# A change to a kernel

A Trainium2 kernel in raw Bass. Each change is traced through the code before it is run; then its result is given, and at the end why.

## The inputs

From the reference program:

~~~python
D_MODEL = 1024
BATCH = 1
SEQ = 512
DEPTH = 2
HEAD_DIM = 64
FOURIER_WIDTH = D_MODEL // 4
FOURIER_CH = HEAD_DIM
N_FOURIER_GROUPS = FOURIER_WIDTH // FOURIER_CH
ATTN_WIDTH = D_MODEL // 2
N_Q_HEADS = ATTN_WIDTH // HEAD_DIM
N_KV_HEADS = 2
KV_WIDTH = N_KV_HEADS * HEAD_DIM
MEM_WIDTH = D_MODEL // 4
N_MEM_HEADS = MEM_WIDTH // HEAD_DIM
N_MEM = 256
MIX_WIDTH = FOURIER_WIDTH + ATTN_WIDTH + MEM_WIDTH
IN_WIDTH = FOURIER_WIDTH + ATTN_WIDTH + 2 * KV_WIDTH + MEM_WIDTH
WINDOW = 128
BLOCK = 128
ROPE_THETA = 10000.0
D_FF = -(-8 * D_MODEL // (3 * 256)) * 256
EPS = 1e-6
NEG_INF = -1e30
D_FF_2 = 2816
NORM_EPS = 1e-6
LRU_WIDTH = 512
LRU_HEADS = 8
LRU_HEAD_DIM = LRU_WIDTH // LRU_HEADS
LRU_CONV_WIDTH = 4
LRU_C = 8.0
MLA_HEADS = 8
QK_NOPE_DIM = 64
QK_ROPE_DIM = 32
V_HEAD_DIM = 64
Q_LORA_RANK = 384
KV_LORA_RANK = 256
Q_BLOCK = 128
CONV_CH = 512
CONV_WIDTH = 31
N_BRANCH = 3
IN_A = 2 * LRU_WIDTH
IN_B = Q_LORA_RANK + KV_LORA_RANK + QK_ROPE_DIM
def setup_inputs(seed=0):
    out = dict(first_inputs(seed))
    for name, value in second_inputs(seed + 1).items():
        if name != "x":
            out[name + "_2"] = value
    return out
def setup_inputs(seed=0):
    import zlib
    import numpy as np
    out = dict(_drawn_inputs(seed))
    spreads = {}
    factors = {'sink': 8.0,
     'ffn1_norm_2': 8.0,
     'mix_norm_2': 4.463,
     'lru_conv_b_2': 2.886,
     'lru_b_gate_2': 25.369,
     'q_norm_2': 8.0,
     'kv_norm_2': 8.0,
     'conv_dw_b_2': 20.977,
     'conv_ln_g_2': 64.0,
     'conv_ln_b_2': 64.0,
     'conv_b_out_2': 47.665,
     'ffn2_norm_2': 8.0,
     'final_norm_2': 21.48,
     'b_in_2': 2.826}
    for name, (base, spread) in spreads.items():
        noise = np.random.default_rng([zlib.crc32(name.encode()), seed]).standard_normal(out[name].shape)
        drawn = base * np.exp(spread * noise) if base else spread * noise
        out[name] = __import__('jax').numpy.asarray(drawn.astype(out[name].dtype))
    for name, factor in factors.items():
        out[name] = (out[name] * factor).astype(out[name].dtype)
    return out
~~~

## The kernel

This version passes the check below. Parts that the changes do not touch are left out, as marked.

~~~python
from contextlib import ExitStack
import numpy as np
import concourse.bass as bass
from concourse import mybir
F32 = mybir.dt.float32
F32R = mybir.dt.float32r
I32 = mybir.dt.int32
ALU = mybir.AluOpType
ACT = mybir.ActivationFunctionType
P = 128
DEPTH = 2
SEQ = 512
D = 1024
DC = D // P
TC = SEQ // P
# ... lines 16 to 90 left out
    before = np.where(i[None, :] >= i[:, None], 0.0, MASKED)
# ... lines 92 to 119 left out
    def one(self, name, by=1):
        self.n[name] = self.n.get(name, 0) + by
        return by
# ... lines 123 to 127 left out
    def next(self, name, by=1):
        self.one(name, by)
        return self.now(name)
# ... lines 131 to 153 left out
SEVEN_ORDER = [(v - (name == "P3"), name) for v in range(N_SEVEN + 1)
               for name in ("P1", "P7", "P3", "P6", "P4", "P2", "P5")
               if (v < N_SEVEN or name == "P3") and (v or name != "P3")]
SEVEN_AT = {key: n + 1 for n, key in enumerate(SEVEN_ORDER)}
N_PRODUCTS = len(SEVEN_ORDER)
COPY_AT = {key: n + 1 for n, key in enumerate(key for key in SEVEN_ORDER if key[1] not in ("P4", "P2"))}
LAST_USE = ("P1", "P1", "P7", "P7", "P6", "P6", "P4", "P4", "P2", "P5", "P3")
# ... lines 161 to 167 left out
def two_blocks(nc, t, out):
# ... lines 169 to 230 left out
    X_SUMS = {"B11": 1, "T3": 3, "T2": 5, "B12": 6, "T4": 7, "B21": 8, "T1": 9, "B22": 10}
    X_FORMS = {"B11": (seven_x[:, 0, :], seven_x[:, 1, :]), "T3": (seven_x[:, 2, :], seven_x[:, 3, :]),
               "T2": (seven_x[:, 4, :], seven_x[:, 5, :]), "T4": (seven_x[:, 6, :], seven_x[:, 7, :]),
# ... lines 234 to 238 left out
    def w_form(name, v, slot):
        if name in ("A11", "A12", "S3", "S2"):
            at = ("A11", "A12", "S3", "S2").index(name) * QUAD
            return w_hi[:, slot, at:at + QUAD], w_lo[:, slot, at:at + QUAD]
        if v == 0:
            at = ("S1", "S4", "A22").index(name)
# ... lines 245 to 247 left out
    def w_sum(name, v, slot):
        if name in ("S3", "S2"):
            at = ("S3", "S2").index(name) * QUAD + 2 * QUAD
            return w_sums[:, slot, at:at + QUAD]
        at = ("S1", "S4").index(name)
# ... lines 253 to 257 left out
    def x_sum(name):
        return x_sums[:, X_SUMS[name], :]
# ... lines 260 to 323 left out
            for b in range(TC):
                first, end = max(b - 1, 0), min(b + 2, TC)
                rows = []
                for r in range(4):
                    half, chunk = (r // 2) * HEAD, 2 * kv + r % 2
                    rows.append((q[half:half + HEAD, chunk, b * P:(b + 1) * P],
                                 k[half:half + HEAD, kv, first * P:end * P]))
                vs = [[v[:, j, kv * HEAD:(kv + 1) * HEAD]] * 2 for j in range(first, end)]
                quads.append(dict(rows=rows, n=(end - first) * P, vs=vs, sink=4 * kv,
                                  mask=c1["window"][:, (first - b + 1) * P:(end - b + 1) * P],
                                  out=y_mix[:, 2 + 2 * kv:4 + 2 * kv, b * P:(b + 1) * P]))
        return quads
    def memory_quads(q, k, v):
        quads = []
        for pair in range(MEM_HEADS // 2):
            for c in range(2):
                rows = []
                for r in range(4):
                    half, b = (r // 2) * HEAD, 2 * c + r % 2
                    rows.append((q[half:half + HEAD, pair, b * P:(b + 1) * P], k[half:half + HEAD, pair, :]))
                vs = [[v[:, j, h * HEAD:(h + 1) * HEAD] for h in (2 * pair, 2 * pair + 1)] for j in range(MEM // P)]
                quads.append(dict(rows=rows, n=MEM, vs=vs, sink=None, mask=causal[:, 0:MEM],
                                  out=y_mix[:, 6 + pair, 2 * c * P:2 * (c + 1) * P].rearrange("p (t e) -> p t e", t=2)))
        return quads
    def mla_row(r):
        return slice(r * (r + 1) // 2 * P, (r + 1) * (r + 2) // 2 * P)
    stack = ExitStack()
    with stack:
        G = [stack.enter_context(nc.psum_tensor(f"products{i}", [P, 2, SEQ], F32)) for i in range(2)]
        B4, B5, B6, B7 = (stack.enter_context(nc.psum_tensor(f"small{i}", [P, SEQ], F32)) for i in range(4))
        sems = {}
        def sem(name):
            sems[name] = stack.enter_context(nc.semaphore(name))
            return sems[name]
        raw_loaded = [sem("raw_loaded0"), sem("raw_loaded1")]
        hi_ready = sem("hi_ready")
        lo_ready = sem("lo_ready")
        piece_done = sem("piece_done")
        read_out = [sem("read_out0"), sem("read_out1")]
        consts_loaded, x_loaded, rows_zeroed = sem("consts_loaded"), sem("x_loaded"), sem("rows_zeroed")
        rows_loaded, pos_loaded, turned = sem("rows_loaded"), sem("pos_loaded"), sem("turned")
        turn_copied, angle, table = sem("turn_copied"), sem("angle"), sem("table")
        soft_in, soft_exp, setup_done = sem("soft_in"), sem("soft_exp"), sem("setup_done")
        sin_done = sem("sin_done")
        x_ready = sem("x_ready")
        src_ready = sem("src_ready")
        ah_ready, al_ready = sem("ah_ready"), sem("al_ready")
        sq_ready, sq_used = sem("sq_ready"), sem("sq_used")
        totals_ready = sem("totals_ready")
        sum_ready = sem("sum_ready")
        pow_asked, pow_done = sem("pow_asked"), sem("pow_done")
        diag_ready = sem("diag_ready")
        root_asked, root_done = sem("root_asked"), sem("root_done")
        dve_step, act_step, pool_step = sem("dve_step"), sem("act_step"), sem("pool_step")
        silu_ready, h_ready, hh_ready, hl_ready = (sem(n) for n in ("silu_ready", "h_ready", "hh_ready", "hl_ready"))
        half_ready, half_hi, half_lo = sem("half_ready"), sem("half_hi"), sem("half_lo")
        seven_done, part_copied = sem("seven_done"), sem("part_copied")
        sums_ready, form_hi, form_lo = sem("sums_ready"), sem("form_hi"), sem("form_lo")
        c11_ready, c21_ready, c22_ready = sem("c11_ready"), sem("c21_ready"), sem("c22_ready")
        y_copied = sem("y_copied")
        mem_loaded, c1_loaded, wf_zeroed, wf_loaded, dft_loaded = (
            sem(n) for n in ("mem_loaded", "c1_loaded", "wf_zeroed", "wf_loaded", "dft_loaded"))
        rot_ready, rot_used, rope_ready = sem("rot_ready"), sem("rot_used"), sem("rope_ready")
        swap_ready, swap_copied = sem("swap_ready"), sem("swap_copied")
        four_ready, four_copied = sem("four_ready"), sem("four_copied")
        s_ready, m_ready, e_ready, p_ready = (sem(n) for n in ("s_ready", "m_ready", "e_ready", "p_ready"))
        t_ready, pt_ready, o_ready, o_used = (sem(n) for n in ("t_ready", "pt_ready", "o_ready", "o_used"))
        fill_done, fill_read = sem("fill_done"), sem("fill_read")
        gate_zeroed, gate_loaded = sem("gate_zeroed"), sem("gate_loaded")
        branch_ready = sem("branch_ready")
        bias_done, xa_ready = sem("bias_done"), sem("xa_ready")
        gates_ready, sig_ready, e2_ready, v_ready = (sem(n) for n in ("gates_ready", "sig_ready", "e2_ready", "v_ready"))
        conv_done, mean_ready, centred, ln_ready = (sem(n) for n in ("conv_done", "mean_ready", "centred", "ln_ready"))
        gate_ready, merged_ready = sem("gate_ready"), sem("merged_ready")
        final_ready, tok_copied, stored = sem("final_ready"), sem("tok_copied"), sem("stored")
        Tally.carrier = sem("wait_carrier")
        row_loads = row_copies(t, rows, columns)
        n_setup_loads = 5
        block = stack.enter_context(nc.Block())
        def col(name, l, c, last=P):
            first, step = columns[name]
            return params[0:last, l * step + first + c:l * step + first + c + 1]
        row_order = (3, 2, 1, 0)
        score_banks = [B4[:], B5[:], B6[:], B7[:]]
        fill_bank, out_bank = G[0][:, 0, :], G[0][:, 1, :]
        window = window_quads(qT, kT, v_tok)
        quads = window + memory_quads(zmT, kmT, vm_tok)
        last_window = len(window)
        def turned_quad(n):
            return X[:, n % 2, :]
        def turn_bank(n):
            return G[1][:, n % 2, :]
        mix_squares = [tile[:, i, :] for tile, n in ((kT, 2), (qT, 4), (zmT, 2)) for i in range(n)]
        mix_order = sum(GROUPS, ())
        n_early = len(mix_order) - len(GROUPS[-1])
        mla_turned = [X[:, 2, :], X[:, 3, :]]
        mla_out = [G[0][:, 0, :], G[0][:, 1, :]]
        conv_squares = [glu[:, i, :] for i in range(LC)]
        lru_tanh, lru_square = (lru_tmp[:, 0, :], lru_tmp[:, 1, :]), (lru_tmp[:, 2, :], rs_b[:])
        rank_squares = [craw_sq[:, i, :] for i in range(5)]
        N_PAIRS = FC // 2
        SEVEN_TOTALS = {"seven_done": N_PRODUCTS, "part_copied": len(COPY_AT), "sums_ready": 2 * N_SEVEN,
                        "form_hi": 4 * N_SEVEN, "form_lo": 3 * N_SEVEN, "c11_ready": N_SEVEN, "c21_ready": N_SEVEN,
                        "c22_ready": N_SEVEN, "silu_ready": N_PAIRS, "h_ready": N_PAIRS}
        def z_bank(pair):
            return G[pair][:, 0, 0:HALF]
        def y_bank(pair):
            return G[pair][:, 1, 0:HALF]
        def w_bank(pair):
            return (B4, B5)[pair][:, 0:HALF]
        def gate_tiles(v):
            if v < 2:
# ... lines 436 to 523 left out
        def _(pe):
# ... lines 525 to 530 left out
            def piece(blocks, first=True, last=True, n=SEQ, fresh=None, hooks=None, signals=True, into=0, ends=False,
# ... lines 532 to 539 left out
                for b, k in order:
                    m, terms = blocks[b]
                    at, hi, lo = terms[k]
# ... lines 543 to 548 left out
                    for q, (w, x) in enumerate(((w_hi, hi), (w_hi, lo), (w_lo, hi))):
# ... lines 550 to 556 left out
            def tall(nk, width, hi, lo, k0=0, blocks=2, **how):
                piece([(P, [(k * width + b * P, hi[:, k0 + k, :], lo[:, k0 + k, :]) for k in range(nk)])
                       for b in range(blocks)], **how)
            def full(fresh=None, blocks=2, hi=a_hi, lo=a_lo, n=SEQ, hooks=None, **how):
                take_unit()
                tall(DC, blocks * P, hi, lo, blocks=blocks, fresh=fresh, n=n, hooks=hooks, **how)
            def sum_channels(n=SEQ):
                pe.wait_ge(sq_used, c.now("sq_used"))
                for i in range(n // P):
                    mm = pe.matmul(B7[:, i:i + 1], X[:, 1, i * P:(i + 1) * P], ones[:, 0:1], start=True, stop=True)
                mm.then_inc(sum_ready, 1)
            def sum_groups(totals, columns=B7[:]):
                pe.wait_ge(totals_ready, c.next("totals_ready"))
                for g, total in enumerate(totals):
                    for i in range(TC):
                        at = g * TC + i
                        mm = pe.matmul(columns[:, at:at + 1], total[:, i * P:(i + 1) * P], ones[:, 0:1], start=True, stop=True)
                mm.then_inc(sum_ready, 1)
            def spread_groups(totals, banks):
                for bank, total in zip(banks, totals):
                    pe.wait_ge(diag_ready, c.next("diag_ready"))
                    pe.matmul(bank, ones[:], total, start=True, stop=True).then_inc(sum_ready, 1)
            def spread(n=SEQ):
                pe.wait_ge(diag_ready, c.next("diag_ready"))
                pe.matmul(B7[:, 0:n], ones[:], X[:, 1, 0:n], start=True, stop=True).then_inc(sum_ready, 1)
            def seven():
                at = {name: c.now(name) for name in SEVEN_TOTALS}
                halves = c.now("half_lo")
                first_unit, first_group = c.unit, c.group
                for v, name in SEVEN_ORDER:
                    slot, pair = (first_unit + v) % 2, (first_group + v) % 2
                    if name == "P1":
                        w, x, out, starts = "A11", "B11", z_bank(pair), True
                        pe.wait_ge(form_lo, at["form_lo"] + 3 * v + 1)
                        if v < 2:
                            pe.wait_ge(read_out[pair], c.now(f"read_out{pair}") + 1)
                        else:
                            pe.wait_ge(part_copied, at["part_copied"] + COPY_AT[v - 2, "P3"])
                    elif name == "P7":
                        w, x, out, starts = "S3", "T3", y_bank(pair), True
                        pe.wait_ge(form_lo, at["form_lo"] + 3 * v + 2)
                        if v >= 2:
                            pe.wait_ge(c21_ready, at["c21_ready"] + v - 1)
                    elif name == "P6":
                        w, x, out, starts = "S2", "T2", z_bank(pair), False
                        pe.wait_ge(part_copied, at["part_copied"] + COPY_AT[v, "P1"])
                    elif name == "P4":
                        w, x, out, starts = "A22", "T4", y_bank(pair), False
                        pe.wait_ge(part_copied, at["part_copied"] + COPY_AT[v, "P7"])
                        pe.wait_ge(lo_ready, c.next("lo_ready"))
                        c.unit += 1
                    elif name == "P2":
                        w, x, out, starts = "A12", "B21", w_bank(pair), True
                        if v >= 2:
                            pe.wait_ge(c11_ready, at["c11_ready"] + v - 1)
                    elif name == "P5":
                        w, x, out, starts = "S1", "T1", z_bank(pair), False
                        pe.wait_ge(form_lo, at["form_lo"] + 3 * v + 3)
                        pe.wait_ge(part_copied, at["part_copied"] + COPY_AT[v, "P6"])
                    else:
                        w, x, out, starts = "S4", "B22", z_bank(pair), False
                        pe.wait_ge(part_copied, at["part_copied"] + COPY_AT[v, "P5"])
                    if v == 0:
                        pe.wait_ge(half_lo, halves + ("P1", "P7", "P6", "P4", "P2", "P5", "P3").index(name) + 1)
                    (wh, wl), (xh, xl) = w_form(w, v, slot), X_FORMS[x]
                    for k in range(4):
                        cut, part = slice(k * P, (k + 1) * P), slice(k * HALF, (k + 1) * HALF)
                        for q, (ww, xx) in enumerate(((wh, xh), (wh, xl), (wl, xh))):
                            mm = pe.matmul(out, ww[:, cut], xx[:, part], start=starts and k == 0 and q == 0,
                                           stop=name in ("P2", "P3", "P4") and k == 3 and q == 2, skip_group_check=True)
                    mm.then_inc(seven_done, 1)
                pe.wait_ge(part_copied, at["part_copied"] + COPY_AT[N_SEVEN - 2, "P3"])
                pe.wait_ge(c21_ready, at["c21_ready"] + N_SEVEN)
                for name in SEVEN_TOTALS:
                    c.one(name, SEVEN_TOTALS[name])
                c.one("half_lo", 7)
            def sums_beside(early=False):
                c.one("sq_used", DC)
                return {(0, 0): sum_channels, (1, 0): spread} if early else {(0, 6): sum_channels, (1, 5): spread}
            def ffn(post_norm, early=False):
                full(fresh="al_ready")
                full(hooks=sums_beside(early))
                for _ in range(2 * N_PLAIN - 2):
                    full()
                seven()
                pairs = c.now("hl_ready")
                c.one("hl_ready", FC // 2)
                for _ in c.turns(pe, 0, 2, PER_TURN["ffn_out"], "ffn_out"):
                    for j in range(2):
                        for k0, nk in ((0, 8), (8, 8), (16, 6)):
                            take_unit()
                            tall(nk, 2 * P, h_hi, h_lo, k0=k0, first=k0 == 0, last=k0 == 16, pairs=pairs + k0 // 2)
                if post_norm:
                    c.one("sq_used", DC)
                    sum_channels()
                    spread()
            def latent_attention():
                for i in range(MLA_HEADS + 2):
                    if i < MLA_HEADS:
                        if i:
                            pe.wait_ge(m_ready, c.next("m_ready"))
                        for r in row_order:
                            n = (r + 1) * P
                            pe.matmul(score_banks[r][:, 0:n], q_head[0:QK, i, r * P:n], kv_head[0:QK, i, 0:n],
                                      start=True, stop=True).then_inc(s_ready, 1)
                    if i >= 2:
                        h = i - 2
                        out = mla_out[h // 2 % 2][h % 2 * HEAD:(h % 2 + 1) * HEAD, :]
                        def turn(kb):
                            for r in range(kb, TC):
                                at = mla_row(r).start + kb * P
                                mm = pe.transpose(turn_bank(kb)[:, (r - kb) * P:(r - kb + 1) * P],
                                                  mla_prob[h % 3][:, at:at + P], ident[:])
                            mm.then_inc(t_ready, 1)
                        def product(kb):
                            pe.wait_ge(pt_ready, c.next("pt_ready"))
                            if kb == 0 and h % 2 == 0 and h >= 4:
                                pe.wait_ge(o_used, c.next("o_used"))
                            mm = pe.matmul(out[:, kb * P:SEQ], v_head[:, kb, h * HEAD:(h + 1) * HEAD],
                                           mla_turned[kb % 2][:, 0:(TC - kb) * P], start=kb == 0, stop=kb == TC - 1)
                            if kb == TC - 1 and h % 2:
                                mm.then_inc(o_ready, 1)
                        pe.wait_ge(p_ready, c.next("p_ready"))
                        turn(0)
                        turn(1)
                        for kb in range(TC):
                            product(kb)
                            if kb + 2 < TC:
                                turn(kb + 2)
                c.one("m_ready")
                c.one("o_used", 2)
            def all_read_out():
                for p in range(2):
# ... lines 690 to 702 left out
            for l in range(DEPTH):
# ... lines 704 to 758 left out
                def fill_tile(hi, lo, b, part, parts=2, n=SEQ):
# ... lines 760 to 766 left out
                    for k in range(part * DC // parts, (part + 1) * DC // parts):
                        for q, (w, x) in enumerate(((w_hi, hi), (w_hi, lo), (w_lo, hi))):
# ... lines 769 to 881 left out
            for l in range(DEPTH):
# ... lines 883 to 953 left out
                def four(at, width, hi, lo):
                    return (P, [(at + k * width, hi[:, k, :], lo[:, k, :]) for k in range(LC)])
# ... lines 956 to 1003 left out
        def _(act):
# ... lines 1005 to 1054 left out
            def seven():
                at = {name: c.now(name) for name in SEVEN_TOTALS}
                halves = c.now("half_ready")
                c.one("half_ready", 4)
                def half_high(name):
                    act.activation(X_FORMS[name][0], x_sum(name), ACT.Copy).then_inc(half_hi, 1)
                def high_aa(v):
# ... lines 1062 to 1064 left out
                    if v >= 2:
                        act.wait_ge(seven_done, at["seven_done"] + SEVEN_AT[v - 2, "P2"])
# ... lines 1067 to 1072 left out
                def high_a22(v):
                    s = (c.split - 1) % 2
                    if v >= 2:
                        act.wait_ge(seven_done, at["seven_done"] + SEVEN_AT[v - 1, "P4"])
# ... lines 1077 to 1084 left out
                for i in range(N_PLAIN):
# ... lines 1086 to 1092 left out
                    if i == 0:
                        unit_done()
                        for n, name in enumerate(("B11", "T3", "T2", "T4")):
                            act.wait_ge(half_ready, halves + n + 1)
# ... lines 1097 to 1106 left out
                for v in range(N_SEVEN + 2):
# ... lines 1108 to 1112 left out
                    if 1 <= v <= N_SEVEN:
                        copied(v - 1, "P5", out_quarter(v - 1, 1, 1), z_bank(1 - pair))
                    if v < N_SEVEN - 1:
                        high_aa(v + 1)
                    elif last:
                        act.wait_ge(seven_done, at["seven_done"] + SEVEN_AT[v - 1, "P2"])
                        split_hi()
                    if v < N_SEVEN:
                        if v and v % 2 == 0:
                            act.wait_ge(h_ready, at["h_ready"] + max(N_PLAIN, v // 2))
                        copied(v, "P1", out_quarter(v, 0, 0), z_bank(pair))
                    if v == 0:
                        copied(v, "P7", p7_tile(v), y_bank(pair))
# ... lines 1126 to 1128 left out
                    if 0 < v < N_SEVEN:
                        if v >= 2:
                            act.wait_ge(c22_ready, at["c22_ready"] + v - 1)
                        copied(v, "P7", p7_tile(v), y_bank(pair))
                    if 1 <= v <= N_SEVEN:
                        copied(v - 1, "P3", out_quarter(v - 1, 0, 1), z_bank(1 - pair))
                        if v % 2:
                            for ready in (c11_ready, c21_ready, c22_ready):
                                act.wait_ge(ready, at[ready.name] + v)
                            act.wait_ge(part_copied, at["part_copied"] + COPY_AT[v - 1, "P3"])
                            act.activation(gate_tiles(v - 1), gate_tiles(v - 1), ACT.Silu).then_inc(silu_ready, 1)
                    if v < N_SEVEN:
                        copied(v, "P6", out_quarter(v, 1, 0), z_bank(pair))
# ... lines 1142 to 1144 left out
                    if v == N_SEVEN:
                        high_of_h(3)
                        act.wait_ge(seven_done, at["seven_done"] + SEVEN_AT[N_SEVEN - 1, "P2"])
# ... lines 1148 to 1447 left out
        def _(dve):
# ... lines 1449 to 1453 left out
            def split_lo():
# ... lines 1455 to 1458 left out
                dve.tensor_tensor(w_lo[:, s, :], raw[:, s, :], w_hi[:, s, :].bitcast(F32), ALU.subtract).then_inc(lo_ready, 1)
# ... lines 1460 to 1497 left out
            def lows_of_x(i, gain, l):
                dve.wait_ge(ah_ready, c.next("ah_ready"))
                dve.scalar_tensor_tensor(a_lo[:, i, :], xT[:, i, :], col(gain, l, i), a_hi[:, i, :].bitcast(F32),
                                         ALU.mult, ALU.subtract).then_inc(al_ready, c.one("al_ready"))
# ... lines 1502 to 1505 left out
            def low_of(dst, full, hi, signal):
                dve.wait_ge(ah_ready, c.next("ah_ready"))
                dve.tensor_tensor(dst, full, hi.bitcast(F32), ALU.subtract).then_inc(sems[signal], 1)
# ... lines 1509 to 1575 left out
            def seven(gain, l):
                at = {name: c.now(name) for name in SEVEN_TOTALS}
                def halves(first, slots, signals):
                    for k in range(4):
# ... lines 1580 to 1583 left out
                        if signals and k == 3:
                            made.then_inc(half_ready, c.one("half_ready"))
                        else:
                            stepped(made)
                def half_low(name):
                    dve.wait_ge(half_hi, c.next("half_hi"))
                    hi, lo = X_FORMS[name]
                    dve.tensor_tensor(lo, x_sum(name), hi.bitcast(F32), ALU.subtract).then_inc(half_lo, c.one("half_lo"))
                def first_sums(v):
# ... lines 1593 to 1595 left out
                    if v >= 2:
                        dve.wait_ge(seven_done, at["seven_done"] + SEVEN_AT[v - 2, "P6"])
                    s3, s2 = (quads_of(w_sum(name, v, s)) for name in ("S3", "S2"))
                    stepped(dve.tensor_tensor(s3, quarter(s, A11), quarter(s, A21), ALU.subtract))
                    settled()
                    dve.tensor_tensor(s2, quarter(s, A22), s3, ALU.subtract).then_inc(sums_ready, 1)
                def other_sums(v):
                    s = (c.split - 1) % 2
                    if v >= 2:
                        dve.wait_ge(seven_done, at["seven_done"] + SEVEN_AT[v - 2, "P3"])
                    s2, s4, s1 = (quads_of(w_sum(name, v, s)) for name in ("S2", "S4", "S1"))
                    dve.wait_ge(sums_ready, at["sums_ready"] + 2 * v + 1)
                    stepped(dve.tensor_tensor(s4, quarter(s, A12), s2, ALU.subtract))
                    dve.tensor_tensor(s1, quarter(s, A21), quarter(s, A22), ALU.add).then_inc(sums_ready, 1)
                def low_aa(v):
                    s = (c.split - 1) % 2
                    hi, lo = w_forms("AA", v, s)
                    whole = raw[:, s, :].rearrange("p (k b n) -> p k b n", b=2, n=P)[:, :, 0, :]
                    dve.wait_ge(form_hi, at["form_hi"] + 4 * v + 1)
                    if v >= 2:
                        dve.wait_ge(seven_done, at["seven_done"] + SEVEN_AT[v - 2, "P2"])
                    dve.tensor_tensor(quads_of(lo), whole, quads_of(hi).bitcast(F32), ALU.subtract).then_inc(form_lo, 1)
                def low_sums(name, v, n):
                    s = (c.split - 1) % 2
                    hi, lo = w_forms(name, v, s)
                    dve.wait_ge(form_hi, at["form_hi"] + 4 * v + n)
                    dve.wait_ge(sums_ready, at["sums_ready"] + 2 * v + 2)
                    settled()
                    dve.tensor_tensor(lo, w_pair_sum(name, v, s), hi.bitcast(F32), ALU.subtract).then_inc(form_lo, 1)
                def low_a22(v):
                    s = (c.split - 1) % 2
                    hi, lo = w_form("A22", v, s)
                    dve.wait_ge(form_hi, at["form_hi"] + 4 * v + 4)
                    if v >= 2:
                        dve.wait_ge(seven_done, at["seven_done"] + SEVEN_AT[v - 1, "P4"])
                    dve.tensor_tensor(quads_of(lo), quarter(s, A22), quads_of(hi).bitcast(F32), ALU.subtract).then_inc(lo_ready, 1)
                def with_p7(v):
                    dve.wait_ge(part_copied, at["part_copied"] + COPY_AT[v, "P5"])
                    out = out_quarter(v, 1, 1)
                    dve.tensor_tensor(out, out, p7_tile(v), ALU.add).then_inc(c22_ready, 1)
                def with_p4(v, pair):
                    dve.wait_ge(part_copied, at["part_copied"] + COPY_AT[v, "P6"])
                    dve.wait_ge(seven_done, at["seven_done"] + SEVEN_AT[v, "P4"])
                    out = out_quarter(v, 1, 0)
                    dve.tensor_tensor(out, out, y_bank(pair), ALU.add).then_inc(c21_ready, 1)
                def with_p2(v, pair):
                    dve.wait_ge(seven_done, at["seven_done"] + SEVEN_AT[v, "P2"])
                    out = out_quarter(v, 0, 0)
                    dve.tensor_tensor(out, out, w_bank(pair), ALU.add).then_inc(c11_ready, 1)
                def gated(v):
                    dve.wait_ge(silu_ready, at["silu_ready"] + N_PLAIN + v // 2 + 1)
                    dve.wait_ge(part_copied, at["part_copied"] + COPY_AT[v, "P3"])
                    for ready in (c11_ready, c21_ready, c22_ready):
                        dve.wait_ge(ready, at[ready.name] + v + 1)
                    dve.tensor_tensor(up_tiles(v), up_tiles(v), gate_tiles(v), ALU.mult).then_inc(h_ready, 1)
                def low_of_h(p):
                    dve.wait_ge(hh_ready, c.next("hh_ready"))
                    two = slice(2 * p, 2 * p + 2)
                    dve.tensor_tensor(h_lo[:, two, :], h_full[:, two, :], h_hi[:, two, :].bitcast(F32),
# ... lines 1655 to 1662 stand in the diff
                    if i == 0:
                        halves(0, (1, 6), True)
                        halves(4, (8, 10), False)
                    else:
                        first_sums(0)
                        other_sums(0)
                        low_aa(0)
                        low_sums("SS", 0, 2)
                        low_sums("S1S4", 0, 3)
                        low_a22(0)
                    piece()
                    p = group()
                    scaled(X[:, 2:4, :], p, rs)
                    dve.wait_ge(silu_ready, at["silu_ready"] + i + 1)
                    dve.wait_ge(read_out[p], c.now(f"read_out{p}"))
                    dve.tensor_tensor(h_full[:, 2 * i:2 * i + 2, :], X[:, 2:4, :], X[:, 0:2, :], ALU.mult).then_inc(h_ready, 1)
                    if i == 0:
                        split_lo()
                        settled()
                        dve.wait_ge(half_ready, c.now("half_ready"))
                        stepped(dve.tensor_tensor(x_sum("T1"), x_sum("B12"), x_sum("B11"), ALU.subtract))
                        dve.tensor_tensor(x_sum("T3"), x_sum("B22"), x_sum("B12"), ALU.subtract).then_inc(half_ready, c.one("half_ready"))
                        settled()
                        dve.tensor_tensor(x_sum("T2"), x_sum("B22"), x_sum("T1"), ALU.subtract).then_inc(
                            half_ready, c.one("half_ready"))
                        dve.wait_ge(half_ready, c.now("half_ready"))
                        dve.tensor_tensor(x_sum("T4"), x_sum("B21"), x_sum("T2"), ALU.subtract).then_inc(
                            half_ready, c.one("half_ready"))
                half_low("B21")
                half_low("T1")
                first = c.group
                for v in range(N_SEVEN):
                    pair = (first + v) % 2
                    last = v == N_SEVEN - 1
                    if last:
                        split_lo()
                    else:
                        first_sums(v + 1)
                    if v:
                        with_p7(v - 1)
                    if not last:
                        low_aa(v + 1)
                    if v == 0:
                        half_low("B22")
                    elif v % 2 == 0:
                        gated(v - 1)
                    if not last:
                        other_sums(v + 1)
                        low_sums("SS", v + 1, 2)
                    else:
                        low_of_h(0)
                    with_p4(v, pair)
                    if not last:
                        low_sums("S1S4", v + 1, 3)
# ... lines 1717 to 1880 left out
            for l in range(DEPTH):
# ... lines 1882 to 1891 left out
                for i in range(DC):
                    dve.wait_ge(ah_ready, c.next("ah_ready"))
                    dve.scalar_tensor_tensor(m_lo[:, i, :], memT[:, i, :], col("g_mem", l, i), m_hi[:, i, :].bitcast(F32),
                                             ALU.mult, ALU.subtract).then_inc(al_ready, c.one("al_ready"))
# ... lines 1896 to 1952 left out
                for i in range(len(quads) + 2):
                    if i < len(quads):
# ... lines 1955 to 1970 left out
                        else:
# ... lines 1972 to 1975 left out
                            negated = dve.tensor_tensor(stats[:, 2, four], stats[:, 3, four], below, ALU.subtract)
# ... lines 1977 to 2188 left out
                    settled()
                for j in range(0, DC // 2, 2):
                    for half in range(2):
                        piece()
                        dve.wait_ge(hl_ready, c.now("hl_ready"))
                        scaled(X[:, 2 * half:2 * half + 2, :], group(), rs)
                        split_lo()
                        if j == 0 and half == 0:
                            dve.wait_ge(sum_ready, c.next("sum_ready"))
                            dve.wait_ge(centred, c.now("centred"))
                            c.apart(dve)
                            for i in range(LC):
                                dve.tensor_tensor(conv[:, i, :], conv[:, i, :], B6[:], ALU.mult).then_inc(ln_ready, c.one("ln_ready"))
                            for i in range(LC):
                                low_of(yc_lo[:, i, :], conv[:, i, :], yc_hi[:, i, :], "branch_ready")
                    for half in range(2):
                        piece()
                        p = group()
                        gates, two = X[:, 2 * half:2 * half + 2, :], slice(2 * (j + half), 2 * (j + half) + 2)
                        dve.wait_ge(gate_ready, c.next("gate_ready"))
                        c.apart(dve)
                        for b in range(2):
                            done = dve.scalar_tensor_tensor(gates[:, b, :], G[p][:, b, :], col("conv_b_out", l, two.start + b),
                                                            gates[:, b, :], ALU.add, ALU.mult)
                        taken(done, p)
                        if half:
                            split_lo()
                        dve.wait_ge(read_out[p], c.now(f"read_out{p}"))
                        dve.tensor_tensor(gates, gates, partial[:, two, :], ALU.add).then_inc(
                            merged_ready, c.one("merged_ready"))
                        dve.wait_ge(merged_ready, c.now("merged_ready"))
                        low_of(mg_lo[:, two, :], gates, mg_hi[:, two, :], "hl_ready")
                        c.one("hl_ready")
                dve.wait_ge(hl_ready, c.now("hl_ready"))
                begin_sum()
                for j in range(4):
                    piece()
                    p = group()
                    x2 = xT[:, 2 * j:2 * j + 2, :]
                    taken(dve.tensor_tensor(x2, x2, G[p][:], ALU.add), p)
                    split_lo()
                    dve.wait_ge(read_out[p], c.now(f"read_out{p}"))
                    low_and_square((2 * j, 2 * j + 1), ("ffn2_norm", l))
                ffn("ffn2_norm", l, None, 0.5, early=True, next_gain=("ffn1_norm", l + 1) if l + 1 < DEPTH else None,
                    last=l + 1 == DEPTH)
            inverse_rms(rs, D)
            first = columns["final_norm"][0]
            for i in range(DC):
                dve.scalar_tensor_tensor(xT[:, i, :], xT[:, i, :], params[:, first + i:first + i + 1], rs[:],
                                         ALU.mult, ALU.mult).then_inc(final_ready, 1)
        @block.gpsimd
        def _(pool):
            c = Tally("gpsimd")
            def inverse_roots(*counts):
# ... lines 2243 to 2248 stand in the diff
            pool.wait_ge(x_loaded, 16)
            for l in range(DEPTH):
                pool.wait_ge(x_ready, c.next("x_ready", DC))
                c.apart(pool)
                pool.dma_start(mem_tok[:], t["mem"].rearrange("o (t p) d -> p (o t) d", p=P)).then_inc(mem_loaded, 16)
                inverse_roots(TC)
                for name, tile in c1.items():
                    at, n = CONSTS[name]
                    pool.dma_start(tile[:], t["consts"][:, at:at + n]).then_inc(c1_loaded, 16)
                pool.memset(wf[:], 0.0).then_inc(wf_zeroed, 1)
                pool.wait_ge(wf_zeroed, c.next("wf_zeroed"))
                c.apart(pool)
                for half in range(2):
                    pool.dma_start(wf[half * HEAD:(half + 1) * HEAD, :, half * HEAD:(half + 1) * HEAD],
                                   t["w_fourier"][bass.ds(l, 1), half::2].rearrange("o j c e -> c (o j) e")).then_inc(wf_loaded, 16)
                inverse_roots(MEM // P)
                pool.wait_ge(fill_done, c.next("fill_done", 4))
                c.apart(pool)
# ... lines 2267 to 2276 stand in the diff
                pool.wait_ge(gate_zeroed, c.next("gate_zeroed"))
                c.apart(pool)
                for half in range(2):
                    for i in range(2):
                        pool.dma_start(
                            gate_w[half * HEAD:(half + 1) * HEAD, :, i, half * HEAD:(half + 1) * HEAD],
                            t["lru_w_gate_2"][bass.ds(l, 1), half::2, :, i * HEAD:(i + 1) * HEAD].rearrange("o j c e -> c (o j) e"),
# ... lines 2284 to 2289 stand in the diff
def row_copies(t, rows, columns):
    whole = {"g_pre_mix": "g_pre_mix", "g_mem": "g_mem", "g_grp": "g_grp", "g_post_mix": "g_post_mix",
             "g_pre_ffn": "g_pre_ffn", "g_post_ffn": "g_post_ffn", "ffn1_norm": "ffn1_norm_2",
             "mix_norm": "mix_norm_2", "conv4_b": "lru_conv_b_2", "lambda": "lru_lambda_2", "q_norm": "q_norm_2",
             "kv_norm": "kv_norm_2", "dw_b": "conv_dw_b_2", "ln_g": "conv_ln_g_2", "ln_b": "conv_ln_b_2",
             "conv_b_out": "conv_b_out_2", "ffn2_norm": "ffn2_norm_2"}
    biases = {"b_a": 0, "b_b": IN_B, "b_c": IN_C, "b_g": IN_G}
    counts = dict(PARAM_ROWS, dw_w=CONV_TAPS * LC)
    out = []
    for name, n in counts.items():
        first, step = columns[name]
        if name != "dw_w":
            dst = rows[first % P:first % P + DEPTH * n, first // P, :]
        if name in whole:
            out.append((dst, t[whole[name]].rearrange("l (c p) -> (l c) p", p=P)))
            continue
        if name == "conv4_w":
            out.append((dst, t["lru_conv_w_2"].rearrange("l k (c p) -> (l k c) p", p=P)))
            continue
        if name == "final_norm":
            out.append((dst, t["final_norm_2"].rearrange("(c p) -> c p", p=P)))
            continue
        for l in range(DEPTH):
            at = first + l * step
            dst = rows[at % P:at % P + n, at // P, :]
            if name in biases:
                src = t["b_in_2"][l, biases[name]:biases[name] + n * P].rearrange("(c p) -> c p", p=P)
            elif name == "b_kpe":
                dst = dst[:, 0:QK]
                src = t["b_in_2"][l:l + 1, IN_C - QK:IN_C]
            elif name in ("b_r", "b_i"):
                half = HEAD * (name == "b_i")
                dst = dst.rearrange("c (t e) -> c t e", t=2)
                src = t["lru_b_gate_2"][l, :, half:half + HEAD].rearrange("(c t) e -> c t e", t=2)
            else:
                assert name == "dw_w"
                src = t["conv_dw_w_2"][l].rearrange("k (c p) -> (k c) p", p=P)
            out.append((dst, src))
    return out
_INS = ["x", "mem", "positions", "w_in", "w_fourier", "w_mem_kv", "w_out", "w_ffn_in", "w_ffn_out", "sink",
        "g_pre_mix", "g_mem", "g_grp", "g_post_mix", "g_pre_ffn", "g_post_ffn",
        "positions_2", "ffn1_norm_2", "ffn1_w1_2", "ffn1_w2_2", "mix_norm_2", "w_in_2", "b_in_2", "lru_conv_w_2",
        "lru_conv_b_2", "lru_w_gate_2", "lru_b_gate_2", "lru_lambda_2", "lru_w_out_2", "q_norm_2", "w_uq_2",
        "kv_norm_2", "w_ukv_2", "mla_w_o_2", "conv_dw_w_2", "conv_dw_b_2", "conv_ln_g_2", "conv_ln_b_2",
        "conv_w_out_2", "conv_b_out_2", "w_out_2", "ffn2_norm_2", "ffn2_w1_2", "ffn2_w2_2", "final_norm_2"]
def kernel(**inputs):
    import concourse.bacc as _bacc
    from concourse.bass_utils import run_bass_kernel_spmd as _run
    nc = _bacc.Bacc("TRN2", target_bir_lowering=False, num_devices=1)
    arrays, t = {}, {}
    for name in _INS:
        arrays[f"in_{name}"] = np.ascontiguousarray(inputs[name])
    arrays["in_consts"] = constants()
# ... lines 2343 to 2349 left out
~~~

## The check

Each version is built for the chip and then run in the instruction-level simulator with its race detector on. The run must end, and the outputs must be finite and agree with the reference within bounds. A version can fail by a data race, a semaphore race, a deadlock, NaN or inf, wrong values, a read of memory that it has not written, or a refusal by the build. The simulator fills memory that was never written with NaN and refuses most reads of bytes that still belong to an earlier tile.

## Change 1, to the kernel above

~~~diff
--- before.py
+++ after.py
@@ -1655,8 +1655,8 @@
                                       ALU.subtract).then_inc(hl_ready, c.one("hl_ready"))
                 for i in range(N_PLAIN):
                     if i:
-                        for name in ("B11", "T3", "T2", "T4"):
-                            half_low(name)
+                        c.one("half_hi", 4)
+                        c.one("half_lo", 4)
                     if i:
                         piece()
                     scaled(X[:, 0:2, :], group(), rs)
@@ -2243,6 +2243,13 @@
                 for n in counts:
                     pool.wait_ge(pow_asked, c.next("pow_asked"))
                     pool.tensor_tensor(mean_sq[:, 0:n], mean_sq[:, 0:n], minus_half[:, 0:n], ALU.pow).then_inc(pow_done, 1)
+            def half_lows():
+                pool.wait_ge(half_ready, c.next("half_ready", 4))
+                for name in ("B11", "T3", "T2", "T4"):
+                    hi, lo = X_FORMS[name]
+                    pool.wait_ge(half_hi, c.next("half_hi"))
+                    pool.tensor_tensor(lo, x_sum(name), hi.bitcast(F32), ALU.subtract).then_inc(half_lo, 1)
+                c.one("half_hi", 3)
             pool.memset(minus_half[:], -0.5).then_inc(pool_step, 1)
             pool.memset(mean_sq[:], 1.0).then_inc(pool_step, 1)
             pool.wait_ge(pool_step, 2)
@@ -2267,10 +2274,13 @@
                 pool.dma_start(dft[:], t["dft"].rearrange("(t p) i n -> p t i n", p=P)).then_inc(dft_loaded, 16)
                 c.one("fill_done", 4)
                 c.one("x_ready", DC)
-                inverse_roots(2 * TC, TC, TC, TC, TC)
+                inverse_roots(2 * TC, TC, TC, TC)
+                half_lows()
+                inverse_roots(TC)
             c.one("piece_done", 2 * 23)
             for l in range(DEPTH):
                 inverse_roots(TC)
+                half_lows()
                 pool.wait_ge(piece_done, c.next("piece_done", 16))
                 c.apart(pool)
                 pool.memset(gate_w[:], 0.0).then_inc(gate_zeroed, 1)
@@ -2284,6 +2294,7 @@
                         ).then_inc(gate_loaded, 16)
                 c.one("piece_done", 80 - 16)
                 inverse_roots(TC, 2 * TC, TC, TC)
+                half_lows()
             inverse_roots(TC)
     if Tally.wrong:
         raise ValueError(sorted({w[:3] for w in Tally.wrong}))
~~~

### Trace

1. The diff, hunk by hunk.
   - DVE `seven`, `if i:`: four `half_low` calls (B11, T3, T2, T4) become `c.one("half_hi", 4)` and `c.one("half_lo", 4)`, which touch only the tally.
   - Pool: new `half_lows()`. It waits on `half_ready` and `half_hi`, reads `x_sum(name)` and the high forms, writes the low forms, increments `half_lo`, and finally steps its `half_hi` tally by 3.
   - Pool, first program: `half_lows()` goes between the last two roots.
   - Pool, second program: one call after the first root of each layer.
   - Pool, second program: one call after the four later roots of each layer.

2. Counts on DVE. The plain loop ran the four `half_low` calls under `if i:`, and the PE tally adds 7 to `half_lo` per `seven`, so they run for one value of `i` (4 + 3 = 7). After the change DVE's `half_hi` tally is 4 when it reaches `half_low("B21")`. That call does `c.next("half_hi")`, so it waits for 5 in the first use, then T1 for 6 and B22 for 7. These are the same values as before.

3. Counts on Pool. `half_ready` rises once in `halves(0, (1, 6), True)` (only `k == 3` signals), then once each for T3, T2 and T4, which makes 4. `c.next("half_ready", 4)` asks for 4, 8, 12 and so on. `half_hi` asks for 1 to 4, then the tally skips 3, so the second use asks for 8 to 11. Only the Act high forms raise `half_hi`, 7 per use, so the counts agree.

4. Number of calls. The first program has one feed-forward per layer and one call. The second has `ffn1` and `ffn2` per layer and two calls. With DEPTH 2 that is 6 calls for 6 runs of `seven`.

5. Can Pool's place among the roots deadlock? In `ffn` the PE calls `sums_beside` within the second `full`, so the pre-norm root is asked before the plain loop's `scaled(..., rs)` on DVE. In the first program `inverse_roots(2 * TC, TC, TC, TC)` ends with that root, and the remaining `TC` is the post-norm root, after `seven`. In the second program the calls follow the `ffn1` and `ffn2` roots. During `half_lows` Pool needs only DVE's `half_ready` and Act's `half_hi`. DVE makes the sums at `i == 0`, and Act's printed high-form loop needs only `half_ready`. Neither printed path waits for Pool's lows, so no cycle appears.

6. Are the operands legal and ready on Pool? `x_sum`, the highs and the lows are slices of `x_sums` and `seven_x`, tiles that DVE also used for this subtraction. All are three-operand elementwise work, and the Trainium skill lists TENSOR_TENSOR as an operation of GpSimd. PSUM tensors here are only `products` and `small`, so no PSUM operand is involved. `half_ready` at 4 covers the B11, T3, T2 and T4 sums; each high is covered by its own `half_hi` value. The RAW side closes by those two waits.

7. Could later DVE work overwrite the sums while Pool reads them? The next `halves` call is in the next feed-forward, after the PE has consumed the lows that its `half_lo` waits cover. Whether `x_sums` shares bytes with another tile is in lines left out. This stays open and carries no weight.

8. Who increments `half_lo` now? Pool: `pool.tensor_tensor(lo, ...).then_inc(half_lo, 1)`, four times. DVE: `dve.tensor_tensor(lo, ...).then_inc(half_lo, c.one("half_lo"))` for B21, T1 and B22. Before the change all seven came from one engine, in order. The PE reads by position: `pe.wait_ge(half_lo, halves + (...).index(name) + 1)`, with P1 (B11) at 1, P7 (T3) at 2, P6 (T2) at 3, P4 (T4) at 4, P2 (B21) at 5, P5 (T1) at 6 and P3 (B22) at 7.

9. Does anything make DVE's B21 increment come after Pool's fourth? `half_low("B21")` waits only `half_hi` 5, which Act raises after its own earlier highs, not after Pool's lows. The DVE lines before it in the `i == 1` trip wait on `piece()`, `silu_ready` and `read_out`. Those come from PE pieces, Act and DVE itself. The PE's first `half_lo` wait is inside `seven()`, after all the `full` calls, so the pieces do not carry Pool's progress either. DVE has no wait on `half_lo`; its `c.one("half_lo", 4)` issues no instruction. The printed Act lines likewise name no `half_lo`.

10. A schedule that shows it. Pool has done B11 only, so `half_lo` is 1. DVE then finishes B21 and T1, so `half_lo` is 3. The PE waits 2 for P7 and 3 for P6; both pass, although the T3 and T2 lows in `seven_x` are still to be written. The Trainium skill states that the engines are independent and synchronise only through semaphores, so nothing else orders Pool with DVE here.

11. Does timing close it? Pool likely has slack: four subtractions against the plain groups on the PE. Slack gives values that may come out right, but not an ordering. The wait for 1 can still be met by either engine's increment as far as the dependencies go.

12. The later uses. Between one `seven` and the next, the PE waits up to `halves + 7`, and the next sums depend on later PE work, so uses do not mix with each other. The fault is inside each use, starting with layer 0's first feed-forward.

13. Weighing. Counts, operands and the order among roots hold. `half_lo` has two unordered sources and position-coded waits, so the PE's wait for P1 is the first that different increments can meet; this holds in the dependency graph whatever the schedule. The consequent read of unfinished lows is a data race that follows from it, and wrong values would need an unlucky order. The forecast is a report of a semaphore race on `half_lo`.

Verdict before the run: it fails with a semaphore race (chance of passing: 7 in 100).

### Result

The version failed with a semaphore race.

~~~text
SemaphoreRace: DVE (I-26631) increments semaphore 142:half_lo from 4 to 5 and is not ordered after PE (I-2650)'s wait for it >= 1, which can be met by Pool (I-33783) (incremented it to 1) and also by this update: on hardware the wait may pass after either.
~~~

## Trying a fix

Steps 8 and 9 found this: DVE's `half_low("B21")` raises `half_lo` from 4 to 5 unordered after Pool's first increment, which meets PE's wait for 1. DVE must wait for Pool's fourth increment before B21; its tally stands at exactly that value there.

~~~diff
--- before.py
+++ after.py
@@ -1689,4 +1689,5 @@
                         dve.tensor_tensor(x_sum("T4"), x_sum("B21"), x_sum("T2"), ALU.subtract).then_inc(
                             half_ready, c.one("half_ready"))
+                dve.wait_ge(half_lo, c.now("half_lo"))
                 half_low("B21")
                 half_low("T1")
~~~

The wait asks for 4, then 11, then 18, so DVE's three increments follow the four that Pool makes and match PE's positions. Pool's later uses follow DVE through `half_ready`. Pool needs only sums and highs made earlier, so no cycle appears in printed lines. The remaining risk is a second fault: the low halves or sums may share bytes with tiles used in lines left out, where Pool's earlier writes could race. Chance of passing: 83 in 100.

The patched version passed the check.

The run confirms that DVE's wait clears the race on `half_lo` and that no second fault shows in the simulator; the patched version was not run on a chip. It is a cure: the PE's positions again name fixed buffers, and Pool keeps its four subtractions. Given up is the overlap of DVE's B21 low, and all DVE work behind it, with Pool's unfinished lows.

## Why change 1 failed

The rule behind the message: an increment that a `>=` wait did not count, but that could meet it in place of one it counted, must be ordered after that wait or after the increments it counted. Before the change all seven came from DVE, in order.

Results on a chip could be wrong: engines synchronise only through semaphores, so DVE's B21 increment could release P1 before Pool has written B11's low. The simulated order did not show this.

The trace in hindsight. Steps 8 to 10 decided it: two engines raise `half_lo`, the PE waits by position, and no printed wait puts DVE's increments after Pool's.

Step 9's list of waits is incomplete: the `i == 1` trip also runs `first_sums(0)` to `low_a22(0)`, which wait on `raw_loaded`, on `sums_ready` and `dve_step`, both raised by DVE itself, and on `form_hi`. The message shows that they add no order, so the step's conclusion stands. Step 9 rested partly on the printed Act lines, and step 7 on left-out lines. Step 10's schedule is legal by the printed waits but was not run; in the simulated order Pool came first. The patched version passed with Pool's placement and operands unchanged, which settles steps 5 to 7 for the simulator only.

To carry over. When part of a run of increments moves to another engine, check every wait that counts positions on that semaphore: with two unordered sources, a value short of their total no longer says which buffer is ready.
